# A change to a kernel

A Trainium2 kernel in raw Bass. Each change is traced through the code before it is run; then its result is given, and at the end why.

## The inputs

From the reference program:

~~~python
D_MODEL = 1024
BATCH = 1
SEQ = 512
DEPTH = 1
N_MIXERS = 2
N_ATTN_LAYERS = (DEPTH + N_MIXERS - 1) // N_MIXERS
N_FOURIER_LAYERS = DEPTH // N_MIXERS
N_DIFF_HEADS = 8
DIFF_HEAD_DIM = D_MODEL // N_DIFF_HEADS // 2
DIFF_V_DIM = 2 * DIFF_HEAD_DIM
Q_BLOCK = 128
N_FOURIER_GROUPS = 4
FOURIER_GROUP_DIM = D_MODEL // N_FOURIER_GROUPS
N_EXPERT_GROUPS = 4
EXPERTS_PER_GROUP = 4
N_EXPERTS = N_EXPERT_GROUPS * EXPERTS_PER_GROUP
EXPERT_TOP_K = 2
D_EXPERT = D_MODEL // 2
N_ADA = 6
ADA_INIT_SCALE = 0.5
EPS = 1e-6
DEPTH_2 = 2
N_ATTN_HEADS = 8
HEAD_DIM = D_MODEL // 16
ATTN_DIM = N_ATTN_HEADS * HEAD_DIM
FORGET_BIAS_MEAN = 3.0
POOL_WINDOWS = (2, 4, 8, 16)
N_POOL_GROUPS = len(POOL_WINDOWS)
POOL_GROUP_DIM = D_MODEL // 8
POOL_DIM = N_POOL_GROUPS * POOL_GROUP_DIM
EVEN_IN_DIM = 3 * ATTN_DIM + N_ATTN_HEADS + POOL_DIM
EVEN_MIX_DIM = ATTN_DIM + POOL_DIM
CONV_DIM = D_MODEL
CONV_WIDTH = 31
D_FF = 2816
FFN_CONV_WIDTH = 3
N_EVEN = (DEPTH_2 + 1) // 2
def setup_inputs(seed=0):
    out = dict(first_inputs(seed))
    for name, value in second_inputs(seed + 1).items():
        if name != "x":
            out[name + "_2"] = value
    return out
def setup_inputs(seed=0):
    import zlib
    import numpy as np
    out = dict(_drawn_inputs(seed))
    spreads = {}
    factors = {'norm_mix': 5.969,
     'norm_ffn': 4.306,
     'attn_lam_q1': 200.0,
     'attn_lam_k1': 53.16,
     'attn_lam_q2': 8.0,
     'attn_lam_k2': 8.0,
     'attn_subln': 6.316,
     'router_group_b': 8.0,
     'router_expert_b': 8.0,
     'even_q_norm_g_2': 6.118,
     'even_k_norm_g_2': 4.964,
     'odd_dw_b_2': 3.254,
     'odd_ln_b_2': 6.627,
     'ffn_conv_b_2': 3.172}
    for name, (base, spread) in spreads.items():
        noise = np.random.default_rng([zlib.crc32(name.encode()), seed]).standard_normal(out[name].shape)
        drawn = base * np.exp(spread * noise) if base else spread * noise
        out[name] = __import__('jax').numpy.asarray(drawn.astype(out[name].dtype))
    for name, factor in factors.items():
        out[name] = (out[name] * factor).astype(out[name].dtype)
    return out
~~~

## The kernel

This version passes the check below. Parts that the changes do not touch are left out, as marked.

~~~python
from contextlib import ExitStack
import concourse.bass as bass
from concourse import mybir
F32 = mybir.dt.float32
F32R = mybir.dt.float32r
I32 = mybir.dt.int32
U32 = mybir.dt.uint32
ALU = mybir.AluOpType
ACT = mybir.ActivationFunctionType
AX = mybir.AxisListType
P = 128
T = 512
NT = T // P
D = 1024
KC = D // P
H = 8
# ... lines 17 to 22 left out
FC = FF // P
WIN = (2, 4, 8, 16)
TAPS = 31
SLOTS = 4
AHEAD = 2
RING = 12
# ... lines 29 to 31 left out
EPS = 1e-6
BIG = 1e30
LAST_FIRST = [KC - 1, KC - 2] + list(range(KC - 2))
A_GROUPS = 32 // SLOTS
STREAM_B = 180
POOL_TAPS = 9
# ... lines 38 to 46 left out
class Cols:
    def __init__(self, widths):
        self.at, self.n = {}, 0
        for name, w in widths:
            self.at[name] = (self.n, w)
            self.n += w
# ... lines 53 to 59 stand in the diff
              ("subln", 1), ("lam", 4), ("router_b", NG + NE), ("even_norm", KC), ("b_f", H),
              ("q_norm", 1), ("k_norm", 1), ("pool_scale", NG), ("odd_norm", KC), ("dw_b", KC),
              ("ln_g", KC), ("ln_b", KC), ("dw_w", KC * TAPS), ("ffn_norm", 2 * KC),
              ("ffn_w", 2 * FC * 2 * 3), ("ffn_b", 2 * FC * 2)])
class Stream:
    def __init__(self, sem, name, src, raw, hi, lo, loaded=None, before=0):
        self.src, self.raw, self.hi, self.lo = src, raw, hi, lo
        self.loaded = [sem(f"{name}_loaded{s}") for s in range(SLOTS)] if loaded is None else loaded
        self.before = before
# ... lines 69 to 71 left out
    def load(self, sp, i, c, src_i=None):
        s = c % SLOTS
        j = i if src_i is None else src_i
# ... lines 75 to 77 left out
    def split_hi(self, act, i, c):
        s = c % SLOTS
        act.wait_ge(self.loaded[s], i * 16 + (self.before + 16 * (c // SLOTS + 1)))
# ... lines 81 to 87 left out
    def ready(self, pe, i, c):
# ... lines 89 to 94 left out
class ExpertStream:
# ... lines 96 to 104 left out
    def split_hi(self, act, base, lap, c):
        loaded, before = self.loaded[c % RING]
        act.wait_ge(loaded, lap * 16 + (before + 16 * (c // RING + 1)))
# ... lines 108 to 113 left out
    def ready(self, pe, base, c):
# ... lines 115 to 119 left out
def build(nc, a, out):
    ctx = ExitStack()
    with ctx:
# ... lines 123 to 126 left out
        const = sb("const", [P, CONST.n])
# ... lines 128 to 136 left out
        tmp = sb("tmp", [P, 4, T])
        ones = sb("ones", [P, P])
# ... lines 139 to 143 left out
        at_p = tmp
        junk = sb("junk", [P, 2, P])
        std, rstd = junk[:, 0], junk[:, 1]
# ... lines 147 to 166 left out
        with ExitStack() as st:
            cond = sb("cond", [P, D], stack=st)
            ada_late = sb("ada_late", [P, SLOTS, D], stack=st)
            rb_kept = sb("rb_kept", [P, T], stack=st)
            with ExitStack() as st2:
                ada = sb("ada", [P, KC, 2, D], stack=st2)
            v = sb("v", [P, NT, D], stack=st)
            hd_qk = sb("hd_qk", [P, 2, 2, T], stack=st)
            at_pt = sb("at_pt", [P, 2, NT, P], stack=st)
            o = sb("o", [P, NT, D], stack=st)
            hd_bias = sb("hd_bias", [P, 2, 2 * T - P], stack=st)
        with ExitStack() as st:
# ... lines 179 to 192 left out
            sel = const[:, CONST["before"].start:CONST["dist"].stop].rearrange("p (h c) -> p h c", h=H)
# ... lines 194 to 208 left out
            act_out = sb("act_out", [P, KC, T], stack=st)
        with ExitStack() as st:
            with ExitStack() as st2:
                h32 = sb("h32", [P, KC, T], stack=st2)
                h_tok = sb("h_tok", [P, NT, D], stack=st2)
# ... lines 214 to 219 stand in the diff
            e_hid = sb("e_hid", [P, FE], stack=st)
            hid_hi = sb("hid_hi", [P, FEC, P], F32R, stack=st)
            hid_lo = sb("hid_lo", [P, FEC, P], F32R, stack=st)
            e_y0 = sb("e_y0", [P, D], stack=st)
            onehot = sb("onehot", [P, 2, NT, P], stack=st)
# ... lines 225 to 236 left out
            e_x = [e_x0, sb("e_x1", [P, D], stack=st)]
            e_y = [e_y0, sb("e_y1", [P, D], stack=st)]
        h_dram = nc.dram_tensor("h_dram", (T, D), F32, kind="Internal").ap()
        y_dram = nc.dram_tensor("y_dram", (2 * T, D), F32, kind="Internal").ap()
        ps = ctx.enter_context(nc.psum_tensor("ps", [P, 8, T], F32))
        SSQ, RB = 7, 6
        def o_bank(h):
            return SSQ if h < 5 else h - 5
# ... lines 245 to 248 left out
        EARLY = CONST["pick"].stop
        LATE_STEPS = 20
        def C(name, i=0, w=None):
            s = CONST[name]
            return const[:, s] if w is None else const[:, s.start + i:s.start + i + w]
        def PR(name, i=0, w=None):
            s = PARAM[name]
            return param[:, s] if w is None else param[:, s.start + i:s.start + i + w]
        def PR_at(name, i, per=1, off=0):
            s = PARAM[name]
            at = i * per + (s.start + off)
            return param[:, at:at + 1] if isinstance(i, int) else param[:, bass.ds(at, 1)]
# ... lines 261 to 275 left out
        x_new, sq_done, sq_free = sems("x_new sq_done sq_free")
        std_done, rstd_done, rms_step, rb_done = sems("std_done rstd_done rms_step rb_done")
# ... lines 278 to 311 left out
        def _(sp):
# ... lines 313 to 358 left out
            for n, m in enumerate(LAST_FIRST):
# ... lines 360 to 363 left out
        def _(act):
            norm = [0]
            def rms_square(n, j, k, ready=None, src=x, sem=x_new):
                if j == 0:
                    sqrt_table()
                if ready is not None:
# ... lines 370 to 384 stand in the diff
                for j, k in enumerate(order):
                    rms_square(n, j, k, ready, src, sem)
            def split_and_square(stream, i, c0, blocks, n, ready, done=0):
                for c in range(KC + 1):
                    if done <= c < blocks:
                        stream.split_hi(act, i, c0 + c + AHEAD)
                    if c:
                        rms_square(n, c - 1, c - 1, ready)
            def rms_std(n):
                act.wait_ge(sq_free, 4 + KC * (n + 1))
                act.activation(std, ps[:, SSQ, 0:P], ACT.Sqrt, bias=C("eps"), scale=1.0 / D).then_inc(std_done, 1)
            def hi_parts(at, bias=None):
                for k in range(KC):
                    act.wait_ge(t_done, at + k + 1)
                    if bias is None:
                        ins = act.activation(h_hi[:, k], tmp[:, k % 4], ACT.Copy)
                    else:
                        ins = act.activation(h_hi[:, k], tmp[:, k % 4], ACT.Identity, bias=bias(k))
                    ins.then_inc(hhi_done, 1)
            act.wait_ge(ones_done, 1)
            act.activation(scrap[:, 1:2], ones[:, 0:1], ACT.Silu)
# ... lines 406 to 409 left out
            for k in range(KC):
                if k == KC // 2:
                    act.wait_ge(in_x1, 16)
                act.wait_ge(sq_free, k + 1)
                act.activation(tmp[:, k % 4], x[:, k], ACT.Square).then_inc(sq_done, 1)
# ... lines 415 to 417 left out
            for k in range(KC):
                act.wait_ge(t_done, k + 1)
                act.activation(h_hi[:, k], tmp[:, k % 4], ACT.Identity, bias=mod[:, k:k + 1]).then_inc(hhi_done, 1)
                sa.split_hi(act, 0, k + 1)
            def stage_bias(h):
                if h >= 2:
                    act.wait_ge(s_free, NT * (h - 1))
                act.activation(hd_bias[:, h % 2], C("dist"), ACT.Copy, scale=C("slope", h, 1)).then_inc(hd_ready, 1)
# ... lines 426 to 439 left out
            def evict_qk(c, bank):
                h, key = (c - KC) // 2, c % 2
                sa.multiplied(act, 0, c)
                act.activation(hd_qk[:, h % 2, key], ps[:, bank], ACT.Copy, scale=1.0 if key else DH ** -0.5)\
                   .then_inc(acc_free, 1)
            def exps(g, half):
                act.wait_ge(nm_ready, g + 1)
                act.activation(at_p[:, g % 2 * 2 + half], at_p[:, g % 2 * 2 + half], ACT.Exp,
                               bias=at_nm[:, g % 2, half:half + 1],
                               accum_out=at_sum[:, g % 2, half:half + 1]).then_inc(exp_ready, 1)
# ... lines 450 to 466 left out
            def o_hi(h):
                act.wait_ge(o_tr, h + 1)
                act.activation(h_hi[:, h], ps[:, o_bank(h)], ACT.Copy, scale=subln[:, 0:1]).then_inc(hhi_done, 1)
            act.wait_ge(lam_mm, 1)
            act.activation(lam_exp[:], ps[:, RB, LAM_AT:LAM_AT + 2], ACT.Exp).then_inc(lam_e, 1)
# ... lines 472 to 480 left out
            for g in range(STEPS):
# ... lines 482 to 487 left out
                if g < CARRY and g % 2:
                    evict_qk(KC + 3 + g // 2, SSQ)
# ... lines 490 to 515 left out
            act.sem_inc(silu_done, 1)
            act.sem_inc(y_evicted, 1)
# ... lines 518 to 547 left out
            with act.Fori(0, n_rounds) as r:
# ... lines 549 to 556 left out
                expert_tokens_hi(r * NE + 1)
                with act.Fori(0, NE // 2 - 1) as m:
                    expert_act(r, m * 2 + 1, 1)
                    expert_act(r, m * 2 + 2, 0)
                expert_act(r, NE - 1, 1)
                hidden_hi(r * NE + (NE - 1))
# ... lines 563 to 573 stand in the diff
            hi_parts(2 * KC)
            for c in range(Q2, Q2 + 3):
                sb_.split_hi(act, 0, c)
            act.wait_ge(f_mm, V_MM + 1)
            act.activation(negc[0:H], ps[0:H, 4], ACT.Copy).then_inc(f_copied, 1)
            sb_.multiplied(act, 0, SLOTS - 1)
# ... lines 580 to 582 left out
            def square_qk(i, key):
                bank = 5 if key else 3 if i else SSQ
# ... lines 585 to 587 left out
                act.activation(sq2[:, key], ps[:, bank], ACT.Square).then_inc(b_sq, 1)
            def ln_qk(i, key):
                act.wait_ge(b_ms, 2 * i + key + 1)
                bank = (SSQ if key else 2) if i else 2 + key
                act.activation(sq2[:, key], ps[:, bank], ACT.Ln, bias=C("eps")).then_inc(b_ln, 1)
            def exp_qk(i, key):
                act.wait_ge(b_ln, 2 * i + key + 1)
                act.activation(sq2[:, key], sq2[:, key], ACT.Exp, scale=-0.5).then_inc(b_rt, 1)
# ... lines 596 to 598 left out
            def pooled_hi(g):
                act.wait_ge(pool_mm, g + 1)
                act.activation(a_hi[:, NG + g], ps[:, SSQ], ACT.Copy, scale=PR("pool_scale", g, 1)).then_inc(hhi_done, 1)
            def g_neg_c(h):
# ... lines 603 to 605 left out
                bank = 0 if h == 0 else 2 if h % 2 else SSQ
                act.activation(nck[:, h % 2], ps[:, bank], ACT.Copy).then_inc(g_nck, 1)
            def g_exps(g):
                n = (g % NT + 1) * P
                act.wait_ge(g_nm, g + 1)
                act.activation(tmp[:, g % 4, 0:n], tmp[:, g % 4, 0:n], ACT.Exp, bias=at_nm[:, g % 2, 0:1],
# ... lines 612 to 619 left out
            def g_out_hi(g):
# ... lines 621 to 623 left out
                act.activation(a_hi[rows, i, q * P:(q + 1) * P], ps[rows, RB, 0:P], ACT.Copy).then_inc(g_hi, 1)
            act.wait_ge(f_step, 2)
            act.activation(fl[:, 2], fl[:, 1], ACT.Exp, scale=-1.0).then_inc(f_exp, 1)
# ... lines 627 to 641 left out
            for g in range(GSTEPS):
                i, t = g // 8, g % 8
                more = i + 1 < H // 2
# ... lines 645 to 678 left out
            def ffn_act(f, n, t_at, i0, c0):
# ... lines 680 to 682 left out
                def up(it, first):
                    for c in range(SLOTS):
                        p, val = c // 2, c % 2
                        if c or not first:
# ... lines 687 to 689 left out
                        act.activation(tmp[:, c], ps[:, c], ACT.Identity,
                                       scale=PR_at("ffn_w", it, 6, 3 * p + (f * 2 + val) * 3 * FC + 2),
                                       bias=PR_at("ffn_b", it, 2, p + (f * 2 + val) * FC)).then_inc(tap0, 1)
                        if val:
                            act.wait_ge(conv_done, it * 4 + (f * 2 * FC + 4 + c))
                            act.activation(tmp[:, c - 1], tmp[:, c - 1], ACT.Silu).then_inc(silu2, 1)
                            act.wait_ge(gv_done, it * 2 + (f * FC + p + 1))
                            at = slice(p, p + 1) if first else bass.ds(it * 2 + p, 1)
                            act.activation(gv_hi[:, at], tmp[:, c:c + 1], ACT.Copy).then_inc(ghi_done, 1)
# ... lines 699 to 709 left out
            rms_squares(5, ready=4 * KC, order=LAST_FIRST)
# ... lines 711 to 713 left out
            def conv_act(it, first):
                for c in range(SLOTS):
                    if c or not first:
                        sb_.split_hi(act, it + 22, 2 + c + AHEAD)
                    if c % 2:
# ... lines 719 to 723 left out
                        for j in range(PE_TAPS):
                            act.activation(diag[:, p, j], C("ident"), ACT.Copy,
                                           scale=PR_at("dw_w", it, 2 * TAPS, p * TAPS + POOL_TAPS + j))\
                               .then_inc(diag_done, 1)
                        act.wait_ge(glu_done, it * 2 + (2 + p + 1))
                        act.activation(part[:, p], glu[:, p, 0:T], ACT.Copy,
                                       scale=PR_at("dw_w", it, 2 * TAPS, p * TAPS)).then_inc(prod_done, 1)
                        for j in range(1, POOL_TAPS):
                            n = p * (POOL_TAPS - 1) + j - 1
                            act.wait_ge(part_step, it * (2 * POOL_TAPS - 2) + (n + 1))
                            act.activation(prod[:, n % 4], glu[:, p, j:j + T], ACT.Copy,
                                           scale=PR_at("dw_w", it, 2 * TAPS, p * TAPS + j)).then_inc(prod_done, 1)
# ... lines 736 to 738 left out
            rms_squares(7, ready=0, src=conv, sem=centred)
            rms_std(7)
            sb_.split_hi(act, 26, 2 + AHEAD)
            for k in range(KC):
                act.wait_ge(t_done, 5 * KC + k + 1)
                act.activation(act_out[:, k], tmp[:, k % 4], ACT.Silu, bias=PR("ln_b", k, 1)).then_inc(ln_silu, 1)
                act.wait_ge(ln_silu, k + 1)
                act.activation(h_hi[:, k], act_out[:, k], ACT.Copy).then_inc(hhi_done, 1)
            split_and_square(sb_, 26, 2, KC, 8, 5 * KC, 1)
            ffn_act(1, 8, 6 * KC, 28, 2)
        @block.tensor
        def _(pe):
# ... lines 751 to 759 stand in the diff
                for t in range(NT):
                    last = pe.matmul(ps[:, bank, t * P:(t + 1) * P], C("pick", t * P, P), rows, start=True, stop=True,
                                     skip_group_check=True)
                last.then_inc(rb_done, 1)
            def unread(n):
                for _ in range(n):
                    pe.matmul(ps[:, 2], C("ident"), const[:, 0:T], start=True, stop=True, skip_group_check=True)
            def rms_sums(n, src=None, first=0):
                for k in range(first, KC):
                    if k == KC - 1:
                        unread(1)
                    rms_sum(n, k, src)
                unread(2)
                pe.wait_ge(rstd_done, n + 1)
                spread(rstd, RB)
                unread(4)
            def parts_made(k, at):
                pe.wait_ge(hlo_done, at + k + 1)
            def product(dst, w, k, first, last, src_hi=None, src_lo=None):
                hi, lo = w
                a_hi = h_hi[:, k] if src_hi is None else src_hi
                a_lo = h_lo[:, k] if src_lo is None else src_lo
                pe.matmul(dst, hi, a_hi, start=first, stop=False, skip_group_check=True)
                pe.matmul(dst, hi, a_lo, start=False, stop=False, skip_group_check=True)
                return pe.matmul(dst, lo, a_hi, start=False, stop=last, skip_group_check=True)
            def two_products(i, c, banks, at=None, stream=sb_, between=None):
                stream.ready(pe, i, c + 1)
                for k in range(KC):
                    if between is not None:
                        between(k)
                    if at is not None and at(k) is not None:
                        parts_made(k, at(k))
# ... lines 792 to 795 left out
            def product_t(dst, w, k, t, first, last):
                hi, lo = w
                tok = slice(t * P, (t + 1) * P)
                pe.matmul(dst, h_hi[:, k, tok], hi, start=first, stop=False, skip_group_check=True)
                pe.matmul(dst, h_lo[:, k, tok], hi, start=False, stop=False, skip_group_check=True)
                return pe.matmul(dst, h_hi[:, k, tok], lo, start=False, stop=last, skip_group_check=True)
            pe.sem_inc(sa.used, SLOTS)
            pe.sem_inc(sq_free, 4)
# ... lines 804 to 806 left out
            pe.wait_ge(rstd_done, 1)
            spread(rstd, RB)
            for k in range(KC):
                sa.ready(pe, 0, k)
# ... lines 811 to 818 left out
            def qk_part(c, bank, half):
                if half == 0:
                    sa.ready(pe, 0, c)
                    if c > KC + 2:
                        pe.wait_ge(acc_free, c - KC)
                for k in range(KC // 2 * half, KC // 2 * (half + 1)):
                    last = product(ps[:, bank], sa.parts(c, k), k, k == 0, k == KC - 1)
                if half:
                    last.then_inc(sa.used, 1)
            def scores(g):
# ... lines 829 to 833 left out
                for half in range(2):
# ... lines 835 to 920 left out
            first = True
            for t in range(NT):
                for j in range(t + 1):
                    pe.matmul(ps[:, RB, t * NE:(t + 1) * NE], C("before") if j == t else ones[:], r16[:, 0, j],
                              start=first, stop=(j == t), skip_group_check=True)
                    first = False
# ... lines 927 to 946 left out
            def turn_hidden(n):
                pe.wait_ge(hid_done, n + 2)
                pe.wait_ge(hid_lo_done, n + 1)
                for f in range(FEC):
                    last = pe.transpose(ps[:, 4, f * P:(f + 1) * P], e_hid[:, f * P:(f + 1) * P], C("ident"))
                last.then_inc(hid_turned, 1)
            def expert_down(base, c0, n):
                pe.wait_ge(hid_lo_done, n + 2)
                pe.wait_ge(y_evicted, n + 1)
                for f in range(FEC):
                    sm.ready(pe, base, c0 + f)
                    for half in range(2):
                        hi, lo = sm.parts(c0 + f, half, T)
                        dst = ps[:, 5 + half]
# ... lines 961 to 975 left out
            pe.sem_inc(sm.used, PARTS_M)
            pe.sem_inc(slots_done, 2)
            pe.sem_inc(e_turned, 2)
            pe.sem_inc(hid_turned, 1)
            pe.wait_ge(rounds_done, 1)
            n_rounds = pe.value_load(rounds[0:1, 0:1], min_val=1, max_val=NT)
            with pe.Fori(0, n_rounds) as r:
                pe.wait_ge(y_evicted, r * NE + 1)
                for s in range(2):
                    pe.wait_ge(onehot_done, r * NE + (s + 1))
                    for t in range(NT):
                        last = pe.matmul(ps[:, RB, s * 4:(s + 1) * 4], onehot[:, s, t], tok_table[:, t, s],
                                         start=(t == 0), stop=(t == NT - 1), skip_group_check=True)
                    last.then_inc(slots_done, 1)
                with pe.Fori(1, NE // 2) as m:
                    for s in range(2):
                        pe.wait_ge(onehot_done, r * NE + m * 2 + (s + 1))
                        for t in range(NT):
                            last = pe.matmul(ps[:, SSQ, bass.ds(m * 8 + s * 4, 4)], onehot[:, s, t],
# ... lines 995 to 1015 left out
            pe.sem_inc(sb_.used, SLOTS)
            pe.wait_ge(y_evicted, n_rounds * NE + 1)
            for t in range(NT):
                pe.wait_ge(y_added, t + 1)
                for k in LAST_FIRST:
                    ins = pe.transpose(ps[:, k, t * P:(t + 1) * P], y_tok[:, 0, t, k * P:(k + 1) * P], C("ident"))
# ... lines 1022 to 1034 stand in the diff
                for k in (2 * c, 2 * c + 1):
                    parts_made(k, 2 * KC)
                    for t in range(NT):
# ... lines 1038 to 1043 stand in the diff
                    last = product(ps[:, bank], sb_.parts(c, k), k, k == 0, k == KC - 1)
                if k1 == KC:
                    last.then_inc(sb_.used, 1)
            def q_part(i, k0, k1):
                if k0 == 0:
                    sb_.ready(pe, 0, Q2 + 3 * i)
# ... lines 1050 to 1053 left out
                in_part(Q2 + 3 * i, 3 if i else SSQ, k0, k1)
            def k_part(i, k0, k1):
                if k0 == 0:
                    sb_.ready(pe, 0, K2 + 3 * i)
# ... lines 1058 to 1062 left out
            def u_part(i, k0, k1):
                if k0 == 0:
                    sb_.ready(pe, 0, U2 + 3 * i)
# ... lines 1066 to 1070 left out
            def mean_square(i, key):
# ... lines 1072 to 1078 left out
                bank = (SSQ if key else 2) if i else 2 + key
                pe.matmul(ps[:, bank], C("pair"), sq2[:, key], start=True, stop=True, skip_group_check=True).then_inc(b_ms, 1)
            def turn_logits():
                pe.wait_ge(f_copied, 1 + 1)
                for t in range(NT):
                    last = pe.transpose(ps[:, RB, t * H:(t + 1) * H], negc[0:H, t * P:(t + 1) * P],
                                        const[0:H, CONST["ident"].start:CONST["ident"].start + H])
                last.then_inc(f_mm, 1)
            def running_sum():
                pe.wait_ge(f_step, 4)
                first = True
                for t in range(NT):
                    for j in range(t + 1):
                        last = pe.matmul(ps[:, RB, (NT + t) * H:(NT + t + 1) * H], C("upto") if j == t else ones[:],
                                         fl[:, 4, j * H:(j + 1) * H], start=first, stop=(j == t), skip_group_check=True)
                        first = False
                last.then_inc(f_mm, 1)
            def turn_sum():
                pe.wait_ge(f_step, 5)
                for t in range(NT):
                    last = pe.transpose(ps[0:H, RB, t * P:(t + 1) * P], cq[:, t], C("ident"))
                last.then_inc(f_mm, 1)
            def g_neg_c(h):
# ... lines 1102 to 1106 left out
                bank = 0 if h == 0 else 2 if h % 2 else SSQ
                pe.matmul(ps[:, bank], sel[0:H, h], negc[0:H], start=True, stop=True, skip_group_check=True).then_inc(g_ck, 1)
            def pooled(g):
# ... lines 1110 to 1114 left out
                pe.matmul(ps[:, SSQ], w_pool[:, g], win[:, g, 16:], start=True, stop=True, skip_group_check=True)\
# ... lines 1116 to 1183 left out
            for g in range(GSTEPS):
                i, t = g // 8, g % 8
                more = i + 1 < H // 2
# ... lines 1187 to 1273 left out
            def taps(q, p):
                pe.wait_ge(glu_done, q + 3)
                pe.wait_ge(diag_done, (q + 1) * PE_TAPS)
                pe.wait_ge(sq_done, q + (MEAN * KC - 1))
# ... lines 1278 to 1294 left out
            pe.sem_inc(pe_taps, 2)
# ... lines 1296 to 1307 left out
        def _(dve):
            def rms_spread(n, mean=False):
                if mean:
                    dve.wait_ge(sq_free, 4 + KC * (n + 1))
                    dve.tensor_scalar(rstd, ps[:, SSQ, 0:P], 1.0 / D, None, ALU.mult).then_inc(rstd_done, 1)
                else:
                    dve.wait_ge(std_done, n + 1 - (n > MEAN))
                    dve.reciprocal(rstd, std).then_inc(rstd_done, 1)
# ... lines 1316 to 1333 left out
            dve.memset(ones[:], 1.0).then_inc(ones_done, 1)
            dve.sem_inc(sa.lo_done, SLOTS)
# ... lines 1336 to 1339 left out
            dve.tensor_scalar(subln[:], PR("subln"), 1.0 - LAM_INIT, None, ALU.mult).then_inc(lam_step, 1)
# ... lines 1341 to 1348 left out
            for k in range(KC):
# ... lines 1350 to 1353 left out
                dve.scalar_tensor_tensor(out=scale1[:, k:k + 1], in0=mod[:, KC + k:KC + k + 1], scalar=1.0,
                                         in1=PR("norm_mix", k, 1), op0=ALU.add, op1=ALU.mult).then_inc(mod_done, 1)
                if k == 0:
                    dve.wait_ge(rb_done, 1)
                    dve.tensor_copy(rb_kept[:], ps[:, RB]).then_inc(rb_copied, 1)
# ... lines 1359 to 1393 left out
            def combined(g):
# ... lines 1395 to 1398 left out
                dve.reciprocal(at_r[:, s], at_sum[:, s]).then_inc(r_ready, 1)
# ... lines 1400 to 1410 left out
            def roots_of_o(h0, h1, n):
                dve.wait_ge(o_std_done, n)
                dve.reciprocal(o_r[:, :, h0:h1], o_std[:, :, h0:h1]).then_inc(o_r_done, 1)
# ... lines 1414 to 1465 left out
            dve.sem_inc(sm.lo_done, RING)
# ... lines 1467 to 1483 left out
            def over(ap, axis, shape):
                return ap.unsqueeze(axis).broadcast_to(shape)
# ... lines 1486 to 1499 left out
            dve.tensor_tensor(r44[:, 0], lg[:, :, 0:NG], over(r4[:, 0], 2, T4), ALU.subtract).then_inc(route_sel, 1)
# ... lines 1501 to 1534 left out
            dve.tensor_scalar(iota_r[:], C("iota"), 1.0, None, ALU.add).then_inc(iota_done, 1)
# ... lines 1536 to 1565 left out
            dve.sem_inc(hid_done, 1)
            dve.sem_inc(hid_lo_done, 1)
            dve.sem_inc(e_lo_done, 1)
            dve.wait_ge(rounds_done, 1)
            n_rounds = dve.value_load(rounds[0:1, 0:1], min_val=1, max_val=NT)
            with dve.Fori(0, n_rounds) as r:
                dve.wait_ge(iota_done, r + 1)
                def slots_of(m):
                    for s in range(2):
                        dve.wait_ge(slots_done, r * NE + m * 2 + (s + 1))
                        dve.tensor_tensor(onehot[:, s], pos1[:, :, bass.ds(m * 2 + s, 1)].broadcast_to([P, NT, P]),
                                          over(iota_r[:], 1, [P, NT, P]), ALU.is_equal).then_inc(onehot_done, 1)
# ... lines 1578 to 1592 left out
                slot_numbers(RB, 0, 2, 0)
# ... lines 1594 to 1596 left out
                slot_numbers(SSQ, 2, NE, 3)
# ... lines 1598 to 1608 left out
                    expert_dve(r, e)
                expert_dve(r, NE - 1)
                hidden_lo(r * NE + (NE - 1))
            dve.wait_ge(sm.lo_done, n_rounds * (12 * NE) + RING)
            dve.sem_inc(sb_.lo_done, SLOTS)
# ... lines 1614 to 1619 stand in the diff
                dve.wait_ge(y_turned, n + 1)
# ... lines 1621 to 1637 stand in the diff
            dve.wait_ge(rb_done, 3)
            normalise(2 * KC, lambda k: gain_e[:, k:k + 1])
            sb_.split_lo(dve, 0, Q2)
            dve.tensor_scalar(gain_q[:], PR("q_norm"), DH ** -0.5, None, ALU.mult).then_inc(f_step, 1)
            dve.wait_ge(rb_done, 4)
            for k in range(KC):
                dve.scalar_tensor_tensor(out=x[:, k], in0=x[:, k], scalar=PR("norm_final", k, 1), in1=ps[:, RB - 1],
# ... lines 1645 to 1647 left out
            dve.tensor_copy(sel[0:H], over(const[0:H, CONST["ident"].start:CONST["ident"].start + H], 2, [H, H, P]))\
# ... lines 1649 to 1652 left out
            dve.tensor_tensor(fl[:, 0].rearrange("p (t h) -> p t h", t=NT),
                              ps[:, RB, 0:NT * H].rearrange("p (t h) -> p t h", t=NT),
                              over(PR("b_f"), 1, [P, NT, H]), ALU.add).then_inc(mix_step, 1)
# ... lines 1656 to 1664 left out
            dve.tensor_copy(cq[:].rearrange("p t h -> p (t h)"), ps[:, RB, NT * H:2 * NT * H]).then_inc(f_step, 1)
            sb_.split_lo(dve, 0, Q2 + 4)
            dve.wait_ge(f_mm, V_MM + 4)
            dve.tensor_scalar(negc[0:H], ps[0:H, RB], -1.0, None, ALU.mult).then_inc(negc_done, 1)
            sb_.split_lo(dve, 0, Q2 + 5)
            def normed_qk(i, key):
                bank = 5 if key else 3 if i else SSQ
                gain = PR("k_norm") if key else gain_q[:, 0:1]
                dve.wait_ge(b_rt, 2 * i + key + 1)
                dve.scalar_tensor_tensor(out=qk2[:, i % 2, key], in0=ps[:, bank], scalar=gain, in1=sq2[:, key],
                                         op0=ALU.mult, op1=ALU.mult).then_inc(qk_new, 1)
            def mix(g):
                w = win[:, g]
                dve.wait_ge(win_step, (g + 1) * (g + 2) // 2)
                dve.tensor_tensor(fix16[:, g % 2], w[:, 16:32], C("invcount", 16 * g, 16), ALU.mult).then_inc(mix_step, 1)
# ... lines 1680 to 1683 left out
            def pooled_lo(g):
                dve.wait_ge(hhi_done, 3 * KC + g + 1)
                dve.scalar_tensor_tensor(out=a_lo[:, NG + g], in0=ps[:, SSQ], scalar=PR("pool_scale", g, 1),
                                         in1=a_hi[:, NG + g].bitcast(F32), op0=ALU.mult, op1=ALU.subtract)\
                   .then_inc(hlo_done, 1)
            def g_biased(g):
# ... lines 1690 to 1696 left out
                dve.tensor_tensor_reduce(out=tmp[:, g % 4, 0:n], in0=ps[:, 0, 0:n], in1=nck[:, h % 2, 0:n], scale=1.0,
# ... lines 1698 to 1703 left out
            def g_normed(g):
                n = (g % NT + 1) * P
                dve.wait_ge(g_exp, g + 1)
                dve.reciprocal(at_r[:, g % 2, 0:1], at_sum[:, g % 2, 0:1]).then_inc(g_r, 1)
                dve.wait_ge(g_r, g + 1)
                dve.tensor_scalar(tmp[:, g % 4, 0:n], tmp[:, g % 4, 0:n], at_r[:, g % 2, 0:1], None, ALU.mult)\
                   .then_inc(g_p, 1)
            def g_out_lo(g):
# ... lines 1712 to 1714 left out
                dve.tensor_tensor(a_lo[rows, i, cols], ps[rows, RB, 0:P], a_hi[rows, i, cols].bitcast(F32),
                                  ALU.subtract).then_inc(g_lo, 1)
            normed_qk(0, 0)
            normed_qk(0, 1)
            g_biased(0)
            g_biased(1)
            g_normed(0)
# ... lines 1722 to 1734 stand in the diff
                    sb_.split_lo(dve, 0, 10 + 3 * i)
                if t == 3 and more:
                    sb_.split_lo(dve, 0, 11 + 3 * i)
                if t == 7 and more:
                    sb_.split_lo(dve, 0, 12 + 3 * i)
                for at, pool in ((2, 0), (10, 1), (18, 2), (26, 3)):
                    if g == at:
# ... lines 1742 to 1756 left out
            def ffn_dve(f, n, h_at, i0, c0):
# ... lines 1758 to 1760 left out
                normalise(h_at, lambda k: PR("ffn_norm", f * KC + k, 1))
                def lo_part(it, p):
                    dve.wait_ge(ghi_done, it * 2 + (f * FC + p + 1))
                    at = slice(p, p + 1) if isinstance(it, int) else bass.ds(it * 2 + p, 1)
                    dve.tensor_tensor(gv_lo[:, at], tmp[:, 2 * p + 1:2 * p + 2], gv_hi[:, at].bitcast(F32), ALU.subtract)\
                       .then_inc(glo_done, 1)
                def up(it, first):
                    for c in range(SLOTS):
                        p, val = c // 2, c % 2
                        if c or not first:
                            sb_.split_lo(dve, it + i0, c0 + c + AHEAD)
                        dve.wait_ge(tap0, it * 4 + (f * 2 * FC + c + 1))
                        for tap in (1, 0):
# ... lines 1774 to 1776 left out
                            dve.scalar_tensor_tensor(
                                out=tmp[:, c, back:], in0=ps[:, c, 0:T - back],
                                scalar=PR_at("ffn_w", it, 6, 3 * p + (f * 2 + val) * 3 * FC + tap),
                                in1=tmp[:, c, back:], op0=ALU.mult, op1=ALU.add).then_inc(tap1 if tap else conv_done, 1)
                        if val:
                            dve.wait_ge(silu2, it * 2 + (f * FC + p + 1))
                            dve.wait_ge(conv_done, it * 4 + (f * 2 * FC + 4 + c + 1))
                            dve.tensor_tensor(tmp[:, c], tmp[:, c - 1], tmp[:, c], ALU.mult).then_inc(gv_done, 1)
# ... lines 1785 to 1794 left out
                for n, m in enumerate(LAST_FIRST):
# ... lines 1796 to 1800 left out
            dve.sem_inc(conv_done, 4)
            dve.sem_inc(glo_done, 2)
# ... lines 1803 to 1805 left out
            dve.sem_inc(glu_done, 2)
# ... lines 1807 to 1810 left out
            def at(ap, q):
                return ap[:, q:q + 1] if isinstance(q, int) else ap[:, bass.ds(q, 1)]
            def taps_dve(it, p):
# ... lines 1814 to 1834 left out
                dve.tensor_tensor(at(conv, q), at(conv, q), own, ALU.add).then_inc(sq_done, 1)
# ... lines 1836 to 1856 left out
            for k in range(KC):
                dve.tensor_tensor(conv[:, k], conv[:, k], ps[:, RB], ALU.subtract).then_inc(centred, 1)
# ... lines 1859 to 1874 left out
        def _(pool):
            def settle(slot):
                return pool.tensor_tensor(pool_carrier[:, slot:slot + 1], C("one"), C("one"), ALU.mult)
            pool.sem_inc(idx_ready, 1)
            pool.sem_inc(y_free, 2)
# ... lines 1880 to 1946 left out
            pool.sem_inc(part_done, 2)
            pool.sem_inc(part_step, 4)
# ... lines 1949 to 1960 left out
def constants():
# ... lines 1962 to 1964 left out
    f = np.zeros((P, CONST.n), np.float32)
    f[:, CONST["ident"]] = p == c
    f[:, CONST["before"]] = p < c
    f[:, CONST["upto"]] = p <= c
    f[:, CONST["dist"]] = np.abs(p - (np.arange(2 * T - P)[None, :] - (T - P)))
    f[:, CONST["causal"]] = np.where(c <= p, 0.0, -BIG)
    f[:, CONST["iota"]] = c
    f[:, CONST["slope"]] = -2.0 ** (-8.0 * np.arange(1, H + 1) / H)
    f[:, CONST["pri"]] = NG - np.arange(NG)
# ... lines 1974 to 1979 stand in the diff
    return f
def by_columns(w):
    k, m = w.shape[0] // P, w.shape[1] // P
    return w.reshape(k, P, m, P).transpose(2, 1, 0, 3).reshape(m, P, k * P)
def by_rows(w, n):
# ... lines 1985 to 1989 left out
def expert_blocks(gate, up, down):
    import numpy as np
    gu = [np.concatenate([by_rows(gate[e], FE), by_rows(up[e], FE)]) for e in range(NE)]
    dn = [by_rows(down[e], D) for e in range(NE)]
# ... lines 1994 to 1999 left out
def stream_b(g):
    import numpy as np
    w = g["even_w_in_2"][0]
    ffn = [[pairs(g["ffn_w_up_2"][f], FC), by_rows(g["ffn_w_down_2"][f], D)] for f in range(2)]
# ... lines 2004 to 2007 left out
def kernel(**inputs):
# ... lines 2009 to 2016 left out
    for name, key in (("ada_b", "ada_b"), ("norm_mix", "norm_mix"), ("norm_ffn", "norm_ffn"),
                      ("norm_final", "norm_final"), ("subln", "attn_subln"), ("even_norm", "even_norm_g_2"),
# ... lines 2019 to 2031 left out
    ada = g["ada_w"][0].T.reshape(6, KC, P, D)
    arrays = {
# ... lines 2034 to 2036 left out
        "c": np.ascontiguousarray(np.broadcast_to(g["c"].reshape(1, D), (P, D))),
        "ada_a": np.ascontiguousarray(ada[0:2].transpose(1, 2, 0, 3)),
        "ada_b4": np.ascontiguousarray(ada[2:6]).reshape(4 * KC, P, D),
        "w_a": np.concatenate([by_rows(w_in[:, 2 * D:], D),
                               by_heads(w_in[:, :D], w_in[:, D:2 * D]), by_columns(g["attn_w_out"][0])])
                 .reshape(-1, SLOTS, P, 1024),
        "w_r": np.concatenate([g["router_group_w"][0], g["router_expert_w"][0].reshape(D, NE)], 1)
# ... lines 2044 to 2057 left out
~~~

## The check

Each version is built for the chip and then run in the instruction-level simulator with its race detector on. The run must end, and the outputs must be finite and agree with the reference within bounds. A version can fail by a data race, a semaphore race, a deadlock, NaN or inf, wrong values, a read of memory that it has not written, or a refusal by the build. The simulator fills memory that was never written with NaN and refuses most reads of bytes that still belong to an earlier tile. The race detector takes semaphore waits and drains, with what follows from them, as order. Queue order serves between TensorE's matmuls and transposes, except in the row-tile case below; on another engine it does not order a compute instruction's write after an earlier compute instruction's read, whatever the distance. It also counts as data races, when nothing orders them, two engines on one PSUM bank and 32-partition quadrant, reads included; two matmuls from different row tiles of one tiling mode into one bank and quadrant; and two Pool instructions in which different Q7 cores both read or both write the same 16 partitions, the cores being counted from each operand's start partition. A wait on an engine's compute instruction covers its earlier compute instructions. Most reads of SBUF or PSUM bytes last written under another tensor's name are refused, padding included.

## Change 1, to the kernel above

~~~diff
--- before.py
+++ after.py
@@ -53,7 +53,7 @@
     def __getitem__(self, name):
         a, w = self.at[name]
         return slice(a, a + w)
-CONST = Cols([("eps", 1), ("one", 1), ("pick", NT * P), ("ident", P), ("upto", P), ("before", P), ("dist", 2 * T - P), ("causal", P),
+CONST = Cols([("eps", 1), ("eps2", 1), ("one", 1), ("pick", NT * P), ("ident", P), ("upto", P), ("before", P), ("dist", 2 * T - P), ("causal", P),
               ("iota", P), ("slope", H), ("pri", NG), ("tok", NT),
               ("invcount", NG * 16), ("pair", P)])
 PARAM = Cols([("ada_b", 6 * KC), ("norm_mix", KC), ("norm_ffn", KC), ("norm_final", KC),
@@ -214,6 +214,7 @@
             y_tok = sb("y_tok", [P, 2, NT, D], stack=st)
             e_x0 = sb("e_x0", [P, D], stack=st)
             rms_t = e_x0[:, 0:4 * P].rearrange("p (n c) -> p n c", n=4)
+            gain_sq = e_x0[:, 4 * P:4 * P + 32 * KC].rearrange("p (k c) -> p k c", k=KC)
             e_hi = sb("e_hi", [P, KC, P], F32R, stack=st)
             e_lo = sb("e_lo", [P, KC, P], F32R, stack=st)
             e_silu = sb("e_silu", [P, FE], stack=st)
@@ -370,15 +371,14 @@
                     act.wait_ge(sem, ready + j + 1)
                 act.wait_ge(sq_free, KC * n + j + 1)
                 act.activation(tmp[:, j % 4], src[:, k], ACT.Square).then_inc(sq_done, 1)
-            def two_squares(ready):
+            def squares_of_both(ready):
                 for j, k in enumerate(LAST_FIRST):
                     if j == 0:
                         sqrt_table()
                     act.wait_ge(x_new, ready + j + 1)
-                    for half in range(2):
-                        act.wait_ge(sq_free, KC * 2 + 2 * j + half + 1)
-                        act.activation(tmp[:, (2 * j + half) % 4], x[:, k], ACT.Square,
-                                       scale=PR("norm_final", k, 1) if half else 1.0).then_inc(sq_done, 1)
+                    act.wait_ge(sq_free, KC * 2 + max(4, 2 * j - 2))
+                    act.activation(tmp[:, j % 4], x[:, k], ACT.Square).then_inc(sq_done, 1)
+                act.sem_inc(sq_done, KC)
             def sqrt_table():
                 act.activation(scrap[:, 0:1], ones[:, 0:1], ACT.Sqrt)
             def rms_squares(n, ready=None, src=x, order=range(KC), sem=x_new):
@@ -563,11 +563,10 @@
                 evict_y(base, 12 * NE - 1, r * NE + (NE - 1), 1)
             for c in range(AHEAD + 1):
                 sb_.split_hi(act, 0, c)
-            two_squares(KC)
-            act.wait_ge(sq_free, 4 + KC * 4)
-            act.activation(std, ps[:, SSQ, 0:P], ACT.Sqrt, bias=C("eps"), scale=1.0 / D).then_inc(std_done, 1)
+            squares_of_both(KC)
             act.wait_ge(rms_step, 2)
-            act.activation(std, rms_t[:, 1], ACT.Sqrt, bias=C("eps")).then_inc(std_done, 1)
+            act.activation(std, rms_t[:, 0], ACT.Sqrt, bias=C("eps2"), scale=1.0 / D).then_inc(std_done, 1)
+            act.activation(rms_t[:, 1], ps[:, SSQ, 0:P], ACT.Sqrt, bias=C("eps"), scale=1.0 / D).then_inc(std_done, 1)
             sb_.split_hi(act, 0, AHEAD + 1)
             act.wait_ge(w2_in, 32)
             act.activation(wf_hi[:], w_f[:], ACT.Copy).then_inc(wf_hi_done, 1)
@@ -751,9 +750,9 @@
             def rms_sum(n, k, src=None):
                 pe.wait_ge(sq_done, KC * n + k + 1)
                 sum_of(tmp[:, k % 4] if src is None else src[:, k], 0, k == 0, k == KC - 1)
-            def sum_of(sq, at, first, end):
+            def sum_of(sq, at, first, end, by=None):
                 for t in range(NT):
-                    last = pe.matmul(ps[32 * t:32 * (t + 1), SSQ, at:at + P], ones[:, 0:32], sq[:, t * P:(t + 1) * P],
+                    last = pe.matmul(ps[32 * t:32 * (t + 1), SSQ, at:at + P], ones[:, 0:32] if by is None else by, sq[:, t * P:(t + 1) * P],
                                      start=first, stop=end, skip_group_check=True, tile_position=(0, 32 * t))
                 last.then_inc(sq_free, 1)
             def spread(rows, bank):
@@ -1022,13 +1021,14 @@
                     if t == NT - 1:
                         ins.then_inc(y_turned, 1)
             pe.wait_ge(x_new, KC + 2)
-            for j in range(KC):
-                for half in range(2):
-                    pe.wait_ge(sq_done, 2 * KC + 2 * j + half + 1)
-                    sum_of(tmp[:, (2 * j + half) % 4], half * P, j == 0 and not half, j == KC - 1)
-            pe.wait_ge(rstd_done, 4)
+            for j, k in enumerate(LAST_FIRST):
+                pe.wait_ge(sq_done, 2 * KC + j + 1)
+                sum_of(tmp[:, j % 4], 0, j == 0, j == KC - 1)
+                sum_of(tmp[:, j % 4], P, False, j == KC - 1, gain_sq[:, k])
+            unread(2)
+            pe.wait_ge(rstd_done, 3)
             spread(rstd, RB)
-            spread(rms_t[:, 2], RB - 1)
+            unread(2)
             pe.wait_ge(wf_done, 1)
             for c in range(SLOTS):
                 sb_.ready(pe, 0, c)
@@ -1038,6 +1038,9 @@
                         last = product_t(ps[:, t], sb_.parts(c, k % 2, T), k, t, k == 0, k == KC - 1)
                     gates = product(ps[0:H, 4], (wf_hi[:, k], wf_lo[:, k]), k, k == 0, k == KC - 1)
                 last.then_inc(sb_.used, 1)
+                if c == 0:
+                    pe.wait_ge(rstd_done, 4)
+                    spread(rms_t[:, 2], RB - 1)
             gates.then_inc(f_mm, 1)
             def in_part(c, bank, k0, k1):
                 for k in range(k0, k1):
@@ -1614,6 +1617,9 @@
             for t in range(NT):
                 dve.wait_ge(y_loaded[t], 16 + 32)
                 dve.tensor_tensor(y_tok[:, 0, t], y_tok[:, 0, t], y_tok[:, 1, t], ALU.add).then_inc(y_added, 1)
+                if t == 0:
+                    gain = over(PR("norm_final"), 2, [P, KC, 32])
+                    dve.tensor_tensor(gain_sq, gain, gain, ALU.mult)
             for c in range(AHEAD + 1):
                 sb_.split_lo(dve, 0, c)
             for n, k in enumerate(LAST_FIRST):
@@ -1621,17 +1627,14 @@
                 dve.scalar_tensor_tensor(out=x[:, k], in0=ps[:, k], scalar=mod[:, 5 * KC + k:5 * KC + k + 1],
                                          in1=x[:, k], op0=ALU.mult, op1=ALU.add).then_inc(x_new, 1)
             dve.tensor_tensor(gain_e[:], PR("norm_final"), PR("even_norm"), ALU.mult)
+            dve.wait_ge(sq_free, 4 + KC * 4)
+            dve.tensor_scalar(rms_t[:, 3], ps[:, SSQ, 0:P], C("eps"), None, ALU.mult).then_inc(rms_step, 1)
+            dve.wait_ge(rms_step, 1)
+            dve.tensor_tensor(rms_t[:, 0], ps[:, SSQ, P:2 * P], rms_t[:, 3], ALU.add).then_inc(rms_step, 1)
             dve.wait_ge(std_done, 3)
-            dve.reciprocal(rms_t[:, 2], std).then_inc(rstd_done, 1)
-            dve.wait_ge(rstd_done, 3)
-            dve.scalar_tensor_tensor(out=rms_t[:, 0], in0=ps[:, SSQ, P:2 * P], scalar=1.0 / D, in1=rms_t[:, 2],
-                                     op0=ALU.mult, op1=ALU.mult).then_inc(rms_step, 1)
-            dve.wait_ge(rms_step, 1)
-            dve.tensor_tensor(rms_t[:, 1], rms_t[:, 0], rms_t[:, 2], ALU.mult).then_inc(rms_step, 1)
+            dve.reciprocal(rstd, std).then_inc(rstd_done, 1)
             dve.wait_ge(std_done, 4)
-            dve.reciprocal(rms_t[:, 3], std).then_inc(rms_step, 1)
-            dve.wait_ge(rms_step, 3)
-            dve.tensor_tensor(rstd, rms_t[:, 3], rms_t[:, 2], ALU.mult).then_inc(rstd_done, 1)
+            dve.reciprocal(rms_t[:, 2], rms_t[:, 1]).then_inc(rstd_done, 1)
             sb_.split_lo(dve, 0, AHEAD + 1)
             dve.wait_ge(wf_hi_done, 1 + 1)
             dve.tensor_tensor(wf_lo[:], w_f[:], wf_hi[:].bitcast(F32), ALU.subtract).then_inc(wf_done, 1)
@@ -1722,13 +1725,13 @@
             for g in range(GSTEPS):
                 i, t = g // 8, g % 8
                 more = i + 1 < H // 2
+                if t == 4 and more:
+                    normed_qk(i + 1, 0)
+                    normed_qk(i + 1, 1)
                 if g + 1 < GSTEPS:
                     g_normed(g + 1)
                 if g + 2 < GSTEPS:
                     g_biased(g + 2)
-                if t == 4 and more:
-                    normed_qk(i + 1, 0)
-                    normed_qk(i + 1, 1)
                 if t == 0 and 0 < i:
                     pooled_lo(i - 1)
                 if t == 1:
@@ -1974,6 +1977,7 @@
     f[:, CONST["tok"]] = p + P * np.arange(NT)
     f[:, CONST["invcount"]] = np.concatenate([1.0 / np.minimum(np.arange(1, 17), w) for w in WIN])
     f[:, CONST["eps"]] = EPS
+    f[:, CONST["eps2"]] = EPS * EPS
     f[:, CONST["pair"]] = (p // DH == c // DH) / DH
     f[:, CONST["one"]] = 1.0
     f[:, CONST["pick"]] = np.repeat(p == 32 * np.arange(NT)[None, :], P, 1)
~~~

### Trace

1. The diff, hunk by hunk.
 - CONST gains the one-column `eps2` after `eps`; later columns move by one.
 - `gain_sq` is a view of `e_x0`, columns 512:768, shape [P, 8, 32].
 - `two_squares` (16 squares) becomes `squares_of_both` (8 squares plus `act.sem_inc(sq_done, KC)`).
 - ACT's tail: both Sqrts now follow `rms_step` 2 and write `std` and `rms_t[:, 1]`.
 - `sum_of` gains `by`, a stationary operand.
 - PE: two sums per square into bank 7, columns 0:128 and 128:256; `unread(2)` twice; the second spread, to bank 5, moves behind product block c = 0.
 - DVE writes `gain_sq` at t = 0, and the root chain is rewritten with `rms_step`, `std_done` and `rstd_done`.
 - `normed_qk` moves ahead of `g_normed` and `g_biased` at t = 4.
 - The host fills `eps2`.

2. Constants. `EARLY = CONST["pick"].stop` still includes `eps2`. The width goes from 2258 to 2259 floats, 9032 to 9036 bytes; on a 32-byte grain both take 9056. `sel` runs from `before` to the end of `dist`, 128 + 896 = 1024 = 8 x 128, as before. fp32 starts remain multiples of 4. This closes.

3. Algebra. With A = sum x², B = sum (gx)², the old product was 1/sqrt(A/D+eps) times 1/sqrt(B/D/(A/D+eps)+eps), which is 1/sqrt(B/D + eps·A/D + eps²). The new chain makes `rms_t[:, 3]` = eps·A, `rms_t[:, 0]` = B + eps·A, then Sqrt with scale 1/D and bias eps². It agrees. `rms_t[:, 2]` is still the first norm's reciprocal root, spread to bank 5.

4. Is B formed right? The stationary operand `gain_sq[:, k]` is [128, 32] and holds g² for chunk k, the moving operand is [128, 128], and the output is 32 partitions at 32t. `enumerate(LAST_FIRST)` pairs j with the same k as ACT does. At j = 0 the first `sum_of` starts each quadrant of bank 7, clearing its bits; the second, with `first=False`, finds columns 128:256 clear and overwrites. For j = 1..7 both accumulate. This is the first-matmul-only idiom the Trainium skill describes under "PSUM — Partial Sum Buffer". Closed.

5. Who writes `gain_sq` before PE reads it? `dve.tensor_tensor(gain_sq, gain, gain, ALU.mult)` has no increment, but the later `x_new` increments on DVE cover it, and PE waits `x_new` >= KC + 2. Earlier users of `e_x0`: DVE has passed `y_loaded[0]`, and loading the expert results presupposes the expert work that read its inputs. The store and load lines are left out. The name is the same tensor, `e_x0`.

6. Square slots. Before this norm `sq_free` reaches 4 + 16 = 20. Square j = 0 waits 16 + max(4, -2) = 20; j = 3 waits 20; j = 4 waits 22, which is both sums of square 0; j = 7 waits 28, both sums of squares 0..3. Each wait frees the slot exactly. The sums end at 36, matching `dve.wait_ge(sq_free, 4 + KC * 4)`.

7. `sq_done` begins at 16. Squares raise it to 17..24, and `act.sem_inc(sq_done, KC)` brings the total to 32, as later norms expect. PE's wait for j = 7 is 16 + 7 + 1 = 24. Does the bulk increment come only after square 7 finishes? Between the last `act.activation(tmp[:, j % 4], x[:, k], ACT.Square)` and `act.sem_inc` there is no wait on `sq_done`. The Trainium skill, in "PSUM — Partial Sum Buffer", separates engine instructions from sequencer-only semaphore operations: the sequencer waits for earlier instructions to be dispatched, not completed, so a detached increment is no completion signal.

8. With real numbers: square 6 is complete, `sq_done` = 23; square 7 is dispatched and still writing `tmp[:, 3]`; the bulk increment takes the count to 31. PE's `pe.wait_ge(sq_done, 2 * KC + j + 1)`, 24, passes, and both sums of j = 7 read `tmp[:, 3]` unwritten by that square. If squares 5..7 are all in flight at 21, the count becomes 29 and even the waits for 22 and 23 are met by it. The wait can be met by either increment.

9. Is something else holding PE back for j = 7? `x_new` is DVE's; `sq_free` is PE's own. The square is announced only through `sq_done`. Other printed `sem_inc` calls are mostly opening credits. One printed hand-over, `dve.wait_ge(sm.lo_done, n_rounds * (12 * NE) + RING)` before `dve.sem_inc(sb_.lo_done, SLOTS)`, puts a wait on DVE's own work first; the new call has no such wait. The suspicion stands, unless the detector counts a detached increment as following the engine's earlier work.

10. Root chain. DVE reads bank 7 after `sq_free` 36, waits `rms_step` 1 before using `rms_t[:, 3]`, and raises `rms_step` to 2. ACT then reads `rms_t[:, 0]` and bank 7, so the two engines do not meet on that bank. `std_done` reaches 3, 4 and `rstd_done` 3, 4. Overwriting `rstd` is behind PE's `sq_free`; `std` is behind `rms_step` 2. Each DVE instruction has at most one PSUM input. `gain_e` is covered by the wait on `rms_step` 1. No cycle is found.

11. PE's fillers write bank 2. DVE has read bank 2 by `x_new` 16, implied by square 7's own increment in the intended order; `product_t` starts bank 2 afresh later. The moved spread writes bank 5, while block c = 0 uses banks 0..4. `rstd_done` 4 is raised on DVE before `normalise`, so `wait_ge(rstd_done, 4)` cannot block. Tensors that later reuse `e_x0`'s bytes are in left-out lines.

12. `normed_qk(i + 1, key)` waits `b_rt` at g = 8i + 4, now before `g_normed(g + 1)`. Whether ACT and PE reach `exp_qk` and `mean_square` without those results lies in left-out loop bodies; the printed lines show no cycle.

13. Weighing. The arithmetic, banks, slot waits and totals hold. The standing fault is the detached `act.sem_inc(sq_done, KC)`: PE's waits for the last squares can be met by an increment not ordered behind them. That is a semaphore race first, with the read of `tmp[:, 3]` as its data consequence. The reordered `normed_qk` is only possible trouble. The forecast is a semaphore race, with doubt over how the detector ranks a detached increment.

Verdict before the run: it fails with a semaphore race (chance of passing: 39 in 100).

### Result

The version failed with a semaphore race.

~~~text
SemaphoreRace: Activation (I-1420) increments semaphore 139:sq_done from 24 to 32 and is not ordered after PE (I-5202)'s wait for it >= 21, which can be met by Activation (I-1410) (incremented it to 21) and also by this update: on hardware the wait may pass after either.
~~~

## Trying a fix

Steps 7 and 8 found it: I-1420 is `act.sem_inc(sq_done, KC)`, 24 to 32; I-1410 is square j = 4, raising it to 21, PE's wait at I-5202. Placed behind `rms_step` 2, the credit follows `sq_free` 36 and thus all eight PE waits.

~~~diff
--- before.py
+++ after.py
@@ -379,5 +379,4 @@
                     act.wait_ge(sq_free, KC * 2 + max(4, 2 * j - 2))
                     act.activation(tmp[:, j % 4], x[:, k], ACT.Square).then_inc(sq_done, 1)
-                act.sem_inc(sq_done, KC)
             def sqrt_table():
                 act.activation(scrap[:, 0:1], ones[:, 0:1], ACT.Sqrt)
@@ -566,4 +565,5 @@
             squares_of_both(KC)
             act.wait_ge(rms_step, 2)
+            act.sem_inc(sq_done, KC)
             act.activation(std, rms_t[:, 0], ACT.Sqrt, bias=C("eps2"), scale=1.0 / D).then_inc(std_done, 1)
             act.activation(rms_t[:, 1], ps[:, SSQ, 0:P], ACT.Sqrt, bias=C("eps"), scale=1.0 / D).then_inc(std_done, 1)
~~~

ACT passes `rms_step` 2 only after DVE has passed `sq_free` 36, whose last increment follows PE's wait for 24. The total stays 32, and nothing on the way to `rms_step` 2 needs the credit, so no cycle arises. What remains is a fault the first one hid: the moved `normed_qk`, the later spread from `rms_t[:, 2]`, or the early write of `gain_sq` over bytes of `e_x0`. Those rest partly on left-out lines, but a pass is likelier. Chance of passing: 73 in 100.

The patched version passed the check.

The run confirms that the credit behind `rms_step` 2 clears the race and that no second fault shows in the check; the patched version was not run on a chip. The patch cures the fault: it reuses a wait that ACT already had and gives up no part of the change. By the rule, `act.wait_ge(sq_done, 3 * KC)` before the credit in its old place should serve as well; no run tested that.

## Why change 1 failed

The deciding rule is settled from the tools' source. For a wait for at least a count, an increment that it did not count is safe when ordered after the wait, or after the increments that the wait counted. The early credit had neither order.

The wait for 21 is the first one open: square 7 waits `sq_free` 16 + 12 = 28, so both sums of squares 0 to 3 are done, and with them PE's waits for 17 to 20. The waits for 22 to 24 were equally open.

Before the change each of the 16 increments was attached to its own square by `then_inc`, and no detached credit could stand in for one.

A chip could be harmed: the Trainium skill's page "PSUM — Partial Sum Buffer" says that a sequencer-only increment can fire while earlier engine work is in flight, so PE could sum a slot of `tmp` before its square is written. No chip run was made.

The trace in hindsight. The verdict before the run was right. Steps 7 and 8 decided it, and step 6's figure of 28 for square 7 explains why the wait for 21 is the one named. Step 9's reservation put the right question, since order behind the counted squares would have made the credit safe; the result shows that the detector does not grant that order to a detached increment. The patched version keeps the root chain, the `gain_sq` sums and the moved `normed_qk`, so as far as the check reaches it settles the doubts of steps 5, 11 and 12, which rested partly on left-out lines.

To carry over. When per-item increments are replaced by one bulk increment that keeps later totals unchanged, check that it is ordered after every wait it could meet, or after the completion of the increments that the wait counts. Standing behind them in the producer's program is not enough for a detached increment.
